# A change to a kernel

A Trainium2 kernel in raw Bass. Each change is traced through the code before it is run; then its result is given, and at the end why.

## The inputs

From the reference program:

~~~python
D_MODEL = 1024
BATCH = 1
SEQ = 1024
DEPTH = 1
DEC_BATCH = 8
DEC_SEQ = 8
PAST_LEN = 8192
PAGE_SIZE = 128
BRANCH_W = D_MODEL // 2
S5_W = BRANCH_W
S5_GROUP = 16
S5_GROUPS = S5_W // S5_GROUP
S5_STATE = 64
S5_DT_MIN = 1e-3
S5_DT_MAX = 1e-1
RWKV_W = BRANCH_W
RWKV_HEAD = 64
RWKV_HEADS = RWKV_W // RWKV_HEAD
DECAY_RANK = 64
ICLR_RANK = 64
GN_EPS = 64e-5
POOL_W = BRANCH_W
POOL_WINDOWS = (2, 4, 8, 16)
POOL_GROUPS = len(POOL_WINDOWS)
POOL_GW = POOL_W // POOL_GROUPS
POOL_BUF = max(POOL_WINDOWS) - 1
N_BRANCH = 3
RWKV_SHIFT_W = 3 * RWKV_W + DECAY_RANK + ICLR_RANK
IN_SIZES = (S5_W, S5_W, RWKV_SHIFT_W, RWKV_W, POOL_W, POOL_W, N_BRANCH * D_MODEL)
IN_W = sum(IN_SIZES)
IN_SPLITS = tuple(int(o) for o in np.cumsum(IN_SIZES)[:-1])
RWKV_SPLITS = tuple(int(o) for o in np.cumsum((RWKV_W, RWKV_W, RWKV_W, DECAY_RANK)))
NORM_EPS = 1e-6
kernel_name = "hybrid_s5_rwkv7_pool_gated_decoder_step"
~~~

The reference program's inputs, by name, type and shape:

~~~text
x_prompt: float32 [1, 1024, 1024]
x_sample: float32 [8, 8, 1024]
state_s5_re: float32 [1, 8, 32, 64]
state_s5_im: float32 [1, 8, 32, 64]
state_rwkv: float32 [1, 8, 8, 64, 64]
state_shift: float32 [1, 8, 1664]
state_pool: float32 [1, 8, 15, 512]
norm_pre: float32 [1, 1024]
norm_post: float32 [1, 1024]
w_in: float32 [1, 1024, 7296]
s5_lam_re: float32 [1, 32, 64]
s5_lam_im: float32 [1, 32, 64]
s5_log_dt: float32 [1, 32]
s5_b_re: float32 [1, 32, 64, 16]
s5_b_im: float32 [1, 32, 64, 16]
s5_c_re: float32 [1, 32, 16, 64]
s5_c_im: float32 [1, 32, 16, 64]
s5_d: float32 [1, 512]
s5_w_glu: float32 [1, 512, 512]
rwkv_mu: float32 [1, 1664]
rwkv_w0: float32 [1, 512]
rwkv_w_w2: float32 [1, 64, 512]
rwkv_a0: float32 [1, 512]
rwkv_w_a2: float32 [1, 64, 512]
rwkv_k_k: float32 [1, 512]
rwkv_k_a: float32 [1, 512]
rwkv_r_k: float32 [1, 8, 64]
rwkv_gn_w: float32 [1, 512]
rwkv_gn_b: float32 [1, 512]
pool_w: float32 [1, 4, 128, 128]
pool_scale: float32 [1, 512]
w_up_s5: float32 [1, 512, 1024]
w_up_rwkv: float32 [1, 512, 1024]
w_up_pool: float32 [1, 512, 1024]
w_o: float32 [1, 1024, 1024]
~~~

## The kernel

This version passes the check below. Parts that the changes do not touch are left out, as marked.

~~~python
from contextlib import ExitStack
import numpy as np
import concourse.bass as bass
from concourse import mybir
ALU = mybir.AluOpType
ACT = mybir.ActivationFunctionType
AX = mybir.AxisListType
F32 = mybir.dt.float32
F32R = mybir.dt.float32r
P = 128
D = 1024
KT = D // P
# ... lines 13 to 29 left out
CH = [(0, 384), (384, 384), (768, 320)]
# ... lines 31 to 57 left out
def phase_start(nc, io, e):
    with nc.semaphore("ident_made") as made, nc.semaphore("eps_made") as eps, nc.Block() as block:
# ... lines 60 to 78 left out
class Setup:
    def __init__(self, nc, io, e, ctx):
        sem = lambda n: ctx.enter_context(nc.semaphore(n))
        self.io, self.e = io, e
        self.rows = ctx.enter_context(nc.sbuf_tensor("vec_rows", [NVEC, P], F32))
        self.shift = ctx.enter_context(nc.sbuf_tensor("shift_rows", [NB, RB * P], F32))
        self.ps = ctx.enter_context(nc.psum_tensor("setup_ps", [P, 512], F32))
        self.ps2 = self.ps[:, HD:HD + RB * NB]
# ... lines 87 to 92 left out
        for name, (at, k) in VAT.items():
# ... lines 94 to 141 left out
    def tensor(self, pe):
        e, rows, shift, ps, ps2, loaded, flipped = self.e, self.rows, self.shift, self.ps, self.ps2, self.loaded, self.flipped
        n_loads = len(VECS) + 3
        pe.wait_ge(loaded, 16 * n_loads)
        pe.transpose(ps[:, 0:NVEC], rows[:, :], e.ident[0:NVEC, 0:NVEC]).then_inc(flipped, 1)
# ... lines 147 to 149 left out
    def vector(self, dve):
        e, ps, ps2, flipped, made = self.e, self.ps, self.ps2, self.flipped, self.made
        ch = Chain(dve, made)
        dve.wait_ge(flipped, 1 + RB)
        ch.after(dve.tensor_copy(e.vec[:, :], ps[:, 0:NVEC]))
        ch.after(dve.tensor_copy(e.shiftT.rearrange("p r b -> p (r b)"), ps2[:, 0:RB * NB]))
        ch.wait()
        at = VAT["k_a"][0]
        ch.after(dve.tensor_scalar(e.one_minus_ka[:, :], e.vec[:, at:at + 4], -1.0, 1.0, ALU.mult, ALU.add))
        ch.wait()
def phase_norm(nc, io, e):
    with ExitStack() as ctx:
        sem = lambda n: ctx.enter_context(nc.semaphore(n))
        sb = lambda n, s, d=F32: ctx.enter_context(nc.sbuf_tensor(n, s, d))
# ... lines 164 to 167 left out
        ps = [ctx.enter_context(nc.psum_tensor(f"hT{i}", [P, 512], F32)) for i in range(4)]
        sq_done, root_done, rs_done, xn_done, flipped, hi_done, lo_done = [sem(n) for n in (
            "sq_done", "root_done", "rs_done", "xn_done", "h_flipped", "hi_done", "lo_done")]
        tiles = [(t * P, P if t < TILES else NB * NS) for t in range(TILES + 1)]
        setup = Setup(nc, io, e, ctx)
        with nc.Block() as block:
# ... lines 174 to 185 left out
            def _(act):
                def hi(t):
                    at, n = tiles[t]
                    act.wait_ge(flipped, t + 1)
                    for q in range(2):
                        v = ps[2 * (t % 2) + q][:, :].rearrange("p (k t) -> p k t", k=4)[:, :, 0:n]
                        act.activation(e.h_hi[:, 4 * q:4 * q + 4, at:at + n], v, ACT.Copy).then_inc(hi_done, 1)
                def split(r):
                    act.wait_ge(e.w_loaded[r], 16)
                    act.activation(e.whi[r], e.wst[r], ACT.Copy).then_inc(e.w_hi, 1)
                def take(u):
                    act.wait_ge(e.p_mm, u + 1)
                    act.activation(chunked(e.proj_out[:, u, 1:1 + NT], 0, CH[0][1]), by_time(e.proj_ps[u][:, 0:CH[0][1]]), ACT.Copy).then_inc(e.p_ev, 1)
# ... lines 199 to 217 left out
            def _(pool):
                def lo(r):
                    pool.wait_ge(e.w_hi, r + 1)
                    pool.tensor_tensor(e.wlo[r], e.wst[r], e.whi[r].bitcast(F32), ALU.subtract).then_inc(e.w_lo, 1)
# ... lines 222 to 225 left out
            def _(dve):
                def lo(t):
                    at, n = tiles[t]
                    for q in range(2):
                        dve.wait_ge(hi_done, 2 * t + q + 1)
                        v = ps[2 * (t % 2) + q][:, :].rearrange("p (k t) -> p k t", k=4)[:, :, 0:n]
                        dve.tensor_tensor(e.h_lo[:, 4 * q:4 * q + 4, at:at + n], v,
                                          e.h_hi[:, 4 * q:4 * q + 4, at:at + n].bitcast(F32), ALU.subtract).then_inc(lo_done, 1)
                dve.wait_ge(g_loaded, 16)
                for t, (at, n) in enumerate(tiles):
                    dve.wait_ge(root_done, t + 1)
                    dve.reciprocal(rstd[0:n, t:t + 1], root[0:n, t:t + 1]).then_inc(rs_done, 1)
                    dve.wait_ge(rs_done, t + 1)
                    if t >= 2:
                        dve.wait_ge(flipped, t - 1)
                    dve.scalar_tensor_tensor(out=xn[0:n, t % 2, :], in0=xt[0:n, t % XR, :], scalar=rstd[0:n, t:t + 1],
                                             in1=gpre_row[0:n, :], op0=ALU.mult, op1=ALU.mult).then_inc(xn_done, 1)
                    if t >= 2:
                        lo(t - 2)
                lo(TILES - 1)
                lo(TILES)
                setup.vector(dve)
            @block.tensor
            def _(pe):
                def first_unit(piece):
                    u, part = divmod(piece, PIECES)
                    if part == 0:
                        pe.wait_ge(lo_done, 2 * 3)
                        pe.wait_ge(e.w_lo, u + 1)
                    w = CH[0][1]
                    for k in range(2 * part, 2 * part + 2):
                        mm = split_mm(pe, e.proj_ps[u][:, 0:w], e.whi[u][:, k], e.wlo[u][:, k], e.h_hi[:, k, 0:w], e.h_lo[:, k, 0:w], k == 0, k == KT - 1)
                    if part == PIECES - 1:
                        mm.then_inc(e.p_mm, 1)
                done = 0
                for t, (at, n) in enumerate(tiles):
                    pe.wait_ge(xn_done, t + 1)
                    if t >= 2:
                        pe.wait_ge(lo_done, 2 * (t - 1))
                    for k in range(KT):
                        mm = pe.transpose(ps[2 * (t % 2) + k // 4][:, (k % 4) * P:(k % 4) * P + n],
                                          xn[0:n, t % 2, k * P:(k + 1) * P], e.ident[0:n, 0:n])
                    mm.then_inc(flipped, 1)
                    for piece in range(done, UNITS_AFTER[t]):
                        first_unit(piece)
                    done = UNITS_AFTER[t]
                setup.tensor(pe)
# ... lines 273 to 278 stand in the diff
def chunked(row, at, w):
    return row.rearrange("p (s j) -> p s j", s=L5)[:, :, at // L5:(at + w) // L5]
def by_time(ps):
    return ps.rearrange("p (j s) -> p s j", s=L5)
def load_w(sp, io, e, n):
    b = (FIRST_BLOCKS + FILL_BLOCKS[:AHEAD])[n]
    sp.dma_start(e.wst[n % RW], io["w_in"][0, :, b * P:(b + 1) * P].rearrange("(k p) m -> p k m", p=P)).then_inc(e.w_loaded[n % RW], 16)
def split_mm(pe, out, whi, wlo, xhi, xlo, first, last):
    pe.matmul(out, whi, xhi, start=first, stop=False)
    pe.matmul(out, whi, xlo, start=False, stop=False)
    return pe.matmul(out, wlo, xhi, start=False, stop=last)
class S5Params:
    PARTS = (("pw", 2 * (L5 + 1) * G), ("wv", 2 * 10 * G), ("bt", 2 * G * GC), ("cst", 2 * G * GC), ("h0", 2 * NB * G), ("mag8", G))
    SIZE = sum(n for _, n in PARTS)
    def __init__(self, tile):
        at = 0
        for name, n in self.PARTS:
            v = tile[:, at:at + n]
            at += n
            if name == "pw":
                self.pw = v.rearrange("p (z s g) -> p z s g", z=2, g=G)
            elif name == "wv":
                self.wv = v.rearrange("p (z s g) -> p z s g", z=2, g=G)
            elif name == "bt":
                self.bt = v.rearrange("p (z g c) -> p z g c", z=2, c=GC)
            elif name == "cst":
                self.cst = v.rearrange("p (z g c) -> p z g c", z=2, c=GC)
            elif name == "h0":
                self.h0 = v.rearrange("p (z b g) -> p z b g", z=2, g=G)
            else:
                self.mag8 = v
class MakeParams:
    LOADS = 17
    def __init__(self, nc, io, ctx, room_a, room_b, room_c):
        sem = lambda n: ctx.enter_context(nc.semaphore(n))
        sb = lambda n, s, d=F32: ctx.enter_context(nc.sbuf_tensor(n, s, d))
        self.io = io
        self.tile = sb("par_tile", [P, S5Params.SIZE])
        self.v = S5Params(self.tile)
        at = 2 * G * GC
        self.crow = room_a[:, 0:at].rearrange("p (k q n) -> p k q n", k=2, q=4)
        self.braw = room_a[:, at:2 * at].rearrange("p (k g c) -> p k g c", k=2, g=G)
        self.tmp = room_b[:, 0:at]
        self.h0rows = room_b[:, at:at + 4 * P].rearrange("p (k q n) -> p k q n", k=2, q=2)
# ... lines 323 to 343 left out
    def tensor(self, pe, e):
        pe.wait_ge(self.loaded, 16 * self.LOADS)
        for q in range(2):
            pe.transpose(self.ps[0][:, q * G:(q + 1) * G], self.lam[:, q, :], e.ident[0:G, 0:G])
# ... lines 348 to 350 left out
        for k in range(2):
            for q in range(2):
                mm = pe.transpose(self.ps[1][:, (2 * k + q) * P:(2 * k + q + 1) * P], self.h0rows[:, k, q, :], e.ident)
# ... lines 354 to 358 left out
    def vector_take(self, dve):
        v = self.v
        dve.wait_ge(self.flipped, 1)
        dve.tensor_copy(self.lam_t.rearrange("p q g -> p (q g)"), self.ps[0][:, 0:2 * G]).then_inc(self.taken, 1)
        for z in range(2):
            dve.tensor_copy(v.cst[:, z].rearrange("p g c -> p (g c)"), self.c_ps[z][:, :]).then_inc(self.taken, 1)
        dve.tensor_copy(v.h0, self.ps[1][:, :].rearrange("p (k b g) -> p k b g", k=2, g=G)).then_inc(self.taken, 1)
    def vector(self, dve):
# ... lines 367 to 401 left out
        dve.sem_inc(self.angle, 1)
# ... lines 403 to 460 left out
        dve.sem_inc(self.made, 1)
# ... lines 462 to 465 left out
def phase_project(nc, io, e):
    blocks, R = FIRST_BLOCKS, RW
    n_it, L = len(blocks) // R, L5
    units = len(UNITS)
    with ExitStack() as ctx:
        sem = lambda n: nc.alloc_semaphore(name=n)
        sb = lambda n, s, d=F32: ctx.enter_context(nc.sbuf_tensor(n, s, d))
        wst, whi, wlo, w_loaded, hi_done, lo_done = e.wst, e.whi, e.wlo, e.w_loaded, e.w_hi, e.w_lo
        out, ps = e.proj_out, e.proj_ps
        Q = [ctx.enter_context(nc.psum_tensor(f"s5_ps{i}", [P, 512], F32)) for i in range(5)]
        stored = [sem(f"p_stored{i}") for i in range(R)]
        mm_done, ev_done, zero = e.p_mm, e.p_ev, sem("p_zero")
# ... lines 478 to 482 left out
        par.ps, par.c_ps = Q[0:2], Q[2:4]
# ... lines 484 to 509 left out
        with nc.Block() as block:
            @block.sync
            def _(sp):
                def store(n):
                    sp.wait_ge(ev_done, LAST_UNIT[n] + 1)
                    if n < WB:
                        sp.dma_start(e.u5_scr[:, n], out[:, n % R, 1:1 + NT].rearrange("p (s j) -> p s j", s=L)).then_inc(stored[n % R], 16)
                    else:
                        sp.dma_start(e.scratch[blocks[n]], out[:, n % R, :]).then_inc(stored[n % R], 16)
                def load_u5(b):
                    sp.wait_ge(stored[b % R], 16 * (b // R + 1))
# ... lines 521 to 534 left out
                for n in range(len(blocks) + R):
                    if R <= n < len(blocks) + AHEAD:
                        sp.wait_ge(lo_done, n - R + 1)
                        load_w(sp, io, e, n)
                    if n == len(blocks) + R - 1:
# ... lines 540 to 544 left out
                    if n >= R:
                        store(n - R)
# ... lines 547 to 552 left out
                for r in range(R):
# ... lines 554 to 557 left out
            def _(pool):
                ch = Chain(pool, ptab)
                for r in range(R):
# ... lines 561 to 568 left out
                def rotations(b, first, last):
# ... lines 570 to 585 left out
                    if last == 7:
                        ch.wait()
                        pool.sem_inc(rot_made, 1)
# ... lines 589 to 595 left out
                for n in range(R, len(blocks) + 2):
                    if n < len(blocks) + AHEAD:
                        pool.wait_ge(hi_done, n + 1)
                        pool.tensor_tensor(wlo[n % R], wst[n % R], whi[n % R].bitcast(F32), ALU.subtract).then_inc(lo_done, 1)
# ... lines 600 to 608 left out
                pool.wait_ge(lo_done, len(blocks) + AHEAD)
            @block.vector
            def _(dve):
# ... lines 612 to 628 left out
                def tables(b):
# ... lines 630 to 633 left out
                    dve.sem_inc(etab, 1)
# ... lines 635 to 637 left out
                    dve.sem_inc(dtab_made, 1)
# ... lines 639 to 648 left out
                def rotate_back(b, k):
# ... lines 650 to 659 left out
                    dve.sem_inc(hdone, 1)
                def forward(b, k):
# ... lines 662 to 668 left out
                    dve.sem_inc(x_used, 1)
# ... lines 670 to 690 left out
                dve.sem_inc(fins, 2)
            @block.tensor
            def _(pe):
                def project(u):
                    n, c = UNITS[u]
                    at, w = CH[c]
                    if c == 0:
                        pe.wait_ge(lo_done, n + 1)
                    pe.wait_ge(ev_done, u - 2)
                    for k in range(KT):
                        mm = split_mm(pe, ps[u % R][:, 0:w], whi[n % R][:, k], wlo[n % R][:, k], e.h_hi[:, k, at:at + w],
                                      e.h_lo[:, k, at:at + w], k == 0, k == KT - 1)
# ... lines 703 to 726 left out
                        pe.wait_ge(es2_sb, 4 * (b + 1))
                        if b == 0:
                            pe.wait_ge(par.taken, 4)
                    if at:
                        pe.wait_ge(x_used, at)
                    for z in range(2):
                        for q, g in enumerate(range(gr.start, gr.stop)):
                            mm = pe.matmul(Q[z][:, q * J5:(q + 1) * J5], es[:, z, g, :], u5[:, g, :], start=True, stop=True)
                    mm.then_inc(x_mm, 1)
                def turn(b, k):
                    gr, n, at = sub(b, k)
                    if at == 0:
                        pe.wait_ge(permd, 3)
                    pe.wait_ge(scan, GB * b + gr.stop)
                    if at:
                        pe.wait_ge(hdone, at)
                    pe.matmul(Q[2][:, 0:n * JP], perm[:, :], gsc[:, gr, :].rearrange("p g j -> p (g j)"), start=True, stop=True).then_inc(i_mm, 1)
                def outputs(b, k):
                    gr, n, at = sub(b, k)
                    if k == 0:
                        pe.wait_ge(toep_loaded, 16 * L * (b + 1))
                        pe.wait_ge(hz, 2 * (b + 1))
                    if at:
                        pe.wait_ge(y_sb, at)
                    pe.wait_ge(hdone, at + 1)
                    for q, g in enumerate(range(gr.start, gr.stop)):
                        o = Q[3][:, q * J5:(q + 1) * J5]
                        pe.matmul(o, toep[:, g, :], u5[:, g, :], start=True, stop=False)
                        mm = pe.matmul(o, dtab[:, g, 1:L + 1, :].rearrange("p t c -> p (t c)"), hprev[:, g, :], start=False, stop=True)
                    mm.then_inc(y_mm, 1)
                def s5(b, at):
                    if at in (3, 4):
                        flip(b, at - 3)
                    if at in (5, 6):
                        kernels(b, at - 5)
                    if at in (7, 8, 9):
                        inputs(b, at - 7)
                    if at in (8, 9, 10):
                        turn(b, at - 8)
                    if at in (9, 10, 11):
                        outputs(b, at - 9)
                def final_states():
                    pe.wait_ge(fins, 2)
                    pe.transpose(Q[0][0:G, 0:P], fin[:, :], e.ident).then_inc(finflip, 1)
# ... lines 771 to 776 stand in the diff
                    project(u)
                    if u == R:
# ... lines 779 to 784 stand in the diff
                    act.wait_ge(w_loaded[n % R], 16 * (n // R + 1))
                    act.activation(whi[n % R], wst[n % R], ACT.Copy).then_inc(hi_done, 1)
                def take(u):
                    n, c = UNITS[u]
                    at, w = CH[c]
                    if c == 0:
                        act.wait_ge(stored[n % R], 16 * (n // R))
                    act.wait_ge(mm_done, u + 1)
                    if n < WB:
                        act.activation(chunked(out[:, n % R, 1:1 + NT], at, w), by_time(ps[u % R][:, 0:w]), ACT.Copy).then_inc(ev_done, 1)
                    else:
                        act.activation(out[:, n % R, 1 + at:1 + at + w], ps[u % R][:, 0:w], ACT.Copy).then_inc(ev_done, 1)
                def take_es(b, h):
                    r = slice(4 * h, 4 * h + 4)
                    act.wait_ge(eflip, 2 * b + h + 1)
                    if h == 0 and b:
                        act.wait_ge(x_mm, 3 * b)
                    act.activation(es[:, 0, r, :], Q[4][:, :].rearrange("p (g n) -> p g n", g=4), ACT.Copy).then_inc(es_sb, 1)
                    act.wait_ge(es_sb, 2 * b + h + 1)
                    act.activation(es[:, 1, r, 0:HD], es[:, 0, r, HD:P], ACT.Copy, scale=-1.0).then_inc(es2_sb, 1)
                    act.activation(es[:, 1, r, HD:P], es[:, 0, r, 0:HD], ACT.Copy).then_inc(es2_sb, 1)
                def take_kernels(b, h):
                    act.wait_ge(kmm, 2 * b + h + 1)
                    act.activation(kt[:, 4 * h:4 * h + 4, :], Q[4][0:GC, :].rearrange("p (g n) -> p g n", g=4), ACT.Copy).then_inc(k_sb, 1)
                def take_y(b, k):
                    gr, n, at = sub(b, k)
                    if k == 0 and b:
                        act.wait_ge(y_st, 16 * L * b)
                    act.wait_ge(y_mm, at + 1)
                    act.activation(ycut[:, gr, :], Q[3][:, 0:n * J5].rearrange("p (g j) -> p g j", g=n), ACT.Copy).then_inc(y_sb, 1)
                def s5(b, at):
                    if at in (3, 4):
                        take_es(b, at - 3)
                    if at in (5, 6):
                        take_kernels(b, at - 5)
                    if at in (9, 10, 11):
                        take_y(b, at - 9)
                act.wait_ge(zero, R)
                for u in range(R, units):
                    if u == units - 1:
                        act.wait_ge(finflip, 2)
                        act.activation(fin_rows[:, :], Q[0][0:G, 0:P], ACT.Copy).then_inc(fin_sb, 1)
                        act.activation(s_rows[:, :, :], Q[1][:, 0:2 * P].rearrange("p (q n) -> p q n", q=2), ACT.Copy).then_inc(fin_sb, 1)
                    take(u)
                    if u == 6:
                        par.scalar(act)
                    if u >= FIRST_S5:
                        s5(*divmod(u - FIRST_S5, PER_BATCH))
                    if u in LAST_UNIT and LAST_UNIT.index(u) + R < len(blocks) + AHEAD:
                        split(LAST_UNIT.index(u) + R)
FILL_BLOCKS = ([B_S5Z + b for b in range(4)] + [B_RWZ + b for b in range(4)] + [B_PLZ + b for b in range(4)]
               + [B_GATE + b for b in range(24)])
# ... lines 837 to 845 stand in the diff
GLU0 = N_UNITS
UP0 = N_UNITS + 3 * WB
def pieces(i, stage_name):
    at = HEAD["end"] + i * BEFORE["end"]
    if i < TILES:
        return at + BEFORE[stage_name]
    return min(N_PIECES, at + BEFORE_SAMPLE.get(stage_name, N_PIECES))
UP_WEIGHTS = ("w_up_s5", "w_up_rwkv", "w_up_pool")
UPS = [(br, m, c) for br in range(3) for m in range(KT) for c in range(3)]
N_UP = len(UPS)
PAIR = 6
POOL_AT = (8, 10, 13, 15)
PROD = [((1, 2), 0), ((3, 5), 0), ((3, 5), 1), ((4, 0), 0)]
XB, TXB, XTB = (1, 2), (3, 5), (4, 0)
class Tile:
    def __init__(self, e, i, prompt):
        self.i, self.prompt = i, prompt
        self.T = P if prompt else NB * NS
        self.halves = (0, 1) if prompt else (0,)
        self.turned = slice(0, P) if prompt else slice(C, P)
        self.levels = 5 if prompt else 2
        self.strict = e.up_strict if prompt else e.s_strict
        self.incl = e.up_incl if prompt else e.s_incl
        self.keep = e.keep_p if prompt else e.keep_s
        self.step = C if prompt else NS
    def fv(self, t):
        return t[:, 0:4 * self.T].rearrange("p (b t) -> p b t", b=4)
def phase_rwkv(nc, io, e):
    with ExitStack() as ctx:
        sem = lambda n: nc.alloc_semaphore(name=n)
        sb = lambda n, s, d=F32: ctx.enter_context(nc.sbuf_tensor(n, s, d))
        wst, whi, wlo, stage = e.fw, e.fw_hi, e.fw_lo, sb("f_out", [P, 3, CH[0][1]])
        fps = [ctx.enter_context(nc.psum_tensor(f"f_ps{i}", [P, 512], F32)) for i in range(2)]
        fw_loaded = [sem(f"fw_loaded{i}") for i in range(2)]
        f_stored = [sem(f"f_stored{i}") for i in range(3)]
        fw_hi, fw_lo, f_mm, f_free = sem("fw_hi"), sem("fw_lo"), sem("f_mm"), sem("f_bank_free")
        tiles = ExitStack()
        sb = lambda n, s, d=F32: tiles.enter_context(nc.sbuf_tensor(n, s, d))
        raw, feats = sb("raw", [P, RB, P + 1]), sb("beta_kappa_rho", [P, 3, 4 * P])
        pm_all = sb("pm", [P, 2 * RB * P + 3 * P])
        pms = [pm_all[:, n * RB * P:(n + 1) * RB * P].rearrange("p (r t) -> p r t", t=P) for n in range(2)]
        fm = lambda n: sb(n, [P, 4 * P])[:, :]
        tw = sb("tw", [64, P])
        sg, av, cs, pr, pi, kk0, sq, nr, kk, kf, bonus, y_tile = (fm(n) for n in (
            "sg", "a_bC", "cs", "decay_prod", "decay_inv", "kk0_b", "sq_alpha", "norm_kC", "kk", "kf_gsq", "rk_bonus", "y_tile"))
        bb, bC, kC, alpha, bt = kk0, av, nr, sq, bonus
        beta, kappa, rho = (feats[:, n] for n in range(3))
        heads3 = lambda n: sb(n, [P, H, HD])[:, :, :]
        vt, bCt, kCt, yk, w_, nz, o_sb = (heads3(n) for n in ("v_t", "bC_t", "kC_t", "ak_v_o", "w_z", "neg_z", "o_sum"))
        o0 = yk
        ab, ak, rb, rk, tm, tt_, xm = (heads3(n) for n in ("ab_t", "ak_t", "rb_t", "rk_t", "t_m", "t_t", "x_m"))
        abm_all = sb("ab_levels", [P, 5, H, C])
        abm = [abm_all[:, n] for n in range(5)]
        s_a, s_b, s_d = e.s_a[:, :, :], sb("s_b", [P, 4, HD])[:, :, :], sb("s_decayed", [P, 4, HD])[:, :, :]
        gsum, gneg, gvar, groot, grs = (sb(n, [P, H]) for n in ("gsum", "gneg", "gvar", "groot", "grs"))
        tmp, cen = w_, o_sb
        gsq, on = kf.rearrange("p (h k) -> p h k", h=H), xm
        s0_rows = sb("s0_rows", [P, NB, 4, HD])[:, :, :, :]
        s0t = pm_all[:, RB * P:RB * P + NB * 4 * HD].rearrange("p (x b k) -> p x b k", x=NB, k=HD)
        s_out = s0t.rearrange("p x b k -> p (x b k)").rearrange("p (b j r) -> p b j r", b=4, j=4)
        vzm = [abm_all[:, 2 * r:2 * r + 2].rearrange("p n h k -> p (n h k)").rearrange("p (o x k) -> p o x k", o=2, x=NB) for r in range(2)]
        kCs, vz = kCt, vt
        ar = pi.rearrange("p (b x z s) -> p b x z s", b=4, x=NB, z=2)
        zo = kk.rearrange("p (z q s) -> p z q s", z=2, s=NS)
        s_new = s0_rows.rearrange("p x b k -> p (x b k)").rearrange("p (b x k) -> p b x k", b=4, x=NB)
        tiles.close()
        sb = lambda n, s, d=F32: ctx.enter_context(nc.sbuf_tensor(n, s, d))
        EX, ES_ = BUF + SEQ, BUF + NS
        act_y, u5, acc = e.early[:, WB:KT], e.early[:, KT + WB:2 * KT], e.early[:, KT:2 * KT]
        y5 = e.early[:, 0:WB].rearrange("p b (t j) -> p b t j", t=L5)
        w5 = e.early[:, KT:KT + 2].rearrange("p b t -> p (b t)")[:, 0:WB * W].rearrange("p (k m) -> p k m", m=W)
        gate5 = e.early[:, KT + 2:KT + 4].rearrange("p b t -> p (b t)")[:, 0:4 * CH[0][1]].rearrange("p (q t) -> p q t", q=4)
        gu, tail = sb("up_gu", [P, 2, CH[0][1]]), sb("rw_tail", [P, RB, 1 + NB * NS])
        tail9, old = sb("shift_cols", [P, RB, 1 + NB]), sb("pool_old", [NB * BUF, W])
        fresh, tail_p = sb("pool_fresh", [P, WB, NB * NS]), sb("pool_tail", [P, WB, BUF])
        pw, inv = sb("pool_weights", [P, WB, P]), sb("pool_inv", [P, WB, BUF])
        sb("gap0", [P, 80])
        ux, usx = sb("pool_ext", [P, 2, EX]), sb("pool_ext_s", [P, WB, NB, ES_])
        tail_s = sb("pool_tail_s", [P, WB, NB * BUF])
# ... lines 925 to 932 left out
        hi_of = (e.h_hi[:, 0:WB], yh, e.h_hi[:, 0:WB])
        lo_of = (e.h_hi[:, WB:KT], yl, e.h_hi[:, WB:KT])
# ... lines 935 to 944 left out
        Q = [ctx.enter_context(nc.psum_tensor(f"q{i}", [P, 512], F32)) for i in range(6)]
# ... lines 946 to 952 left out
        def vb(name, T, blocks=None):
# ... lines 954 to 963 left out
        up_banks = [fps[0], fps[1], Q[0], Q[1]]
# ... lines 965 to 970 left out
        with nc.Block() as block:
            @block.sync
            def _(sp):
# ... lines 974 to 991 left out
                def store(g):
                    for c, (at, n) in enumerate(CH):
# ... lines 994 to 1011 left out
                def load_gate(n):
                    br, m, c = UPS[n]
                    at, w = CH[c]
# ... lines 1015 to 1019 left out
                for g in range(n):
# ... lines 1021 to 1026 left out
                    if g == n - 1:
                        for r in range(3):
                            sp.wait_ge(f_stored[r], 16 * (n - 1))
                        sp.wait_ge(f_mm, N_UNITS)
# ... lines 1031 to 1056 left out
            def _(pool):
                def lo(g):
                    pool.wait_ge(fw_hi, g + 1)
                    pool.tensor_tensor(wlo[:, g % 2], wst[:, g % 2], whi[:, g % 2].bitcast(F32), ALU.subtract).then_inc(fw_lo, 1)
                pool.sem_inc(fw_lo, AHEAD)
# ... lines 1062 to 1066 left out
                def body(t):
# ... lines 1068 to 1079 left out
                    lo_until(pieces(i, "end"))
# ... lines 1081 to 1086 left out
                def merged_low(m):
                    pool.wait_ge(m_hi, m + 1)
                    pool.tensor_tensor(e.h_lo[:, m], acc[:, m], e.m_hi[:, m].bitcast(F32), ALU.subtract).then_inc(m_lo, 1)
                lo_until(HEAD["end"])
# ... lines 1091 to 1106 left out
            def _(act):
                def hi(g):
                    act.wait_ge(fw_loaded[g % 2], w_count(g))
                    act.activation(whi[:, g % 2], wst[:, g % 2], ACT.Copy).then_inc(fw_hi, 1)
                act.sem_inc(fw_hi, AHEAD)
                act.sem_inc(f_free, 2)
                done = [0]
                def evacuate_to(count):
                    while done[0] < count // PIECES:
                        u = done[0]
                        g, c = divmod(u, 3)
                        n = CH[c][1]
                        if g:
                            act.wait_ge(f_stored[c], 16 * g)
                        act.wait_ge(f_mm, u + 1)
                        act.activation(stage[:, c, 0:n], fps[u % 2][:, 0:n], ACT.Sigmoid if FILL_BLOCKS[g] >= B_GATE else ACT.Silu).then_inc(f_free, 1)
# ... lines 1123 to 1149 left out
                def body(t):
# ... lines 1151 to 1153 left out
                    def gelu_part(c):
                        at, n = CH[c]
# ... lines 1156 to 1159 left out
                    def gate_part(q):
                        n = CH[q // WB][1]
                        act.wait_ge(f_mm, GLU0 + q + 1)
                        if q >= 4:
                            act.wait_ge(out5, q - 3)
                        act.activation(gate5[:, q % 4, 0:n], fps[(GLU0 + q) % 2][:, 0:n], ACT.Sigmoid).then_inc(f_free, 1)
                    def high5(c):
                        at, n = CH[c]
# ... lines 1168 to 1238 left out
                    evacuate("ssq")
                    if t.prompt:
                        decays(Tile(e, i + 1, i + 1 < TILES))
                    evacuate("end")
# ... lines 1243 to 1266 left out
                def up_high(g):
                    act.wait_ge(f_mm, UP0 + PAIR * (g - N_FILL - 1))
                    hi(g)
                def pool_high(g):
                    act.wait_ge(f_mm, UP0 + 3 * KT)
# ... lines 1272 to 1287 left out
                evacuate_to(HEAD["lora"])
                gates(Tile(e, 0, True))
                evacuate_to(HEAD["ssq"])
                decays(Tile(e, 0, True))
                evacuate_to(HEAD["end"])
# ... lines 1293 to 1333 left out
            def _(dve):
# ... lines 1335 to 1401 left out
                def body(t):
# ... lines 1403 to 1406 left out
                    else:
# ... lines 1408 to 1411 left out
                        dve.sem_inc(ev["ar_sb"], 1)
# ... lines 1413 to 1476 left out
                    def inner5(c):
                        at, n = CH[c]
# ... lines 1479 to 1481 left out
                    def outer5(q):
                        c, m = divmod(q, WB)
                        at, n = CH[c]
# ... lines 1485 to 1487 left out
                    def low5(c):
                        at, n = CH[c]
                        dve.wait_ge(f_mm, GLU0 + WB * (c + 1))
# ... lines 1491 to 1570 left out
                def pool_block(g):
# ... lines 1572 to 1582 left out
                    dve.sem_inc(p_ready, 1)
                def pool_scale(g):
# ... lines 1585 to 1590 left out
                    for c, (at, n) in enumerate(CH):
# ... lines 1592 to 1597 left out
                def up(n):
                    br, m, c = UPS[n]
                    at, w = CH[c]
                    dve.wait_ge(f_mm, UP0 + n + 1)
# ... lines 1602 to 1664 left out
                        pool_block(2)
                    if b == 9:
                        level(3, 0)
                        level(3, 1)
                    if b == 10:
                        level(3, 2)
                        level(3, 3)
                    if b == 11:
                        pool_scale(2)
                        pool_block(3)
                    if b == 13:
                        pool_scale(3)
            @block.tensor
            def _(pe):
                mm_ = pe.matmul
                one = dict(start=True, stop=True)
                def sample_state():
                    pe.wait_ge(ev["s0_loaded"], 16)
                    pe.wait_ge(ev["s_sb"], 2 * TILES)
                    pe.wait_ge(ev["o0_sb"], 2 * TILES)
                    pe.wait_ge(ev["gates"], 8 * TILES + 8)
                    pe.wait_ge(ev["floor"], TILES + 1)
                    rows = s0_rows.rearrange("p x b k -> p (x b) k")
                    for r, bank in enumerate((0, 3, 4, 5)):
                        for q in range(8):
                            for par in (0, 1):
                                h0 = slice(HD * par, HD * par + HD)
                                mm = mm_(Q[bank][h0, q * HD:(q + 1) * HD], rows[h0, 8 * r + q, :], e.ident[h0, h0], **one)
                        mm.then_inc(ev["s0_mm"], 1)
                def lora(t):
                    i, T = t.i, t.T
                    pe.wait_ge(ev["tanh"], i + 1)
                    pe.wait_ge(ev["pm"], i + 1)
                    if i:
                        pe.wait_ge(ev["o0_sb"], 2 * i)
                        pe.wait_ge(ev["nz_sb"], 2 * i)
                    for b in range(4):
                        mm_(Q[0][:, b * T:(b + 1) * T], e.lora_w[0:64, b * P:(b + 1) * P], tw[:, 0:T], **one)
                        mm = mm_(Q[3][:, b * T:(b + 1) * T], e.lora_w[64:128, b * P:(b + 1) * P], pms[i % 2][64:128, 12, 0:T], **one)
                    mm.then_inc(ev["lora_mm"], 1)
                def norms(t):
                    i, T = t.i, t.T
                    pe.wait_ge(ev["sq"], i + 1)
# ... lines 1708 to 1714 stand in the diff
                        r, (at, n) = (u // 3) % 2, CH[u % 3]
                        if part == 0:
                            if u % 3 == 0:
                                pe.wait_ge(fw_lo, u // 3 + 1)
                            pe.wait_ge(f_free, u + 1)
                        for k in range(2 * part, 2 * part + 2):
                            mm = split_mm(pe, fps[u % 2][:, 0:n], whi[:, r, k], wlo[:, r, k], e.h_hi[:, k, at:at + n],
                                          e.h_lo[:, k, at:at + n], k == 0, k == KT - 1)
                        if part == PIECES - 1:
                            mm.then_inc(f_mm, 1)
                        issued[0] += 1
                def glu(q):
                    c, m = divmod(q, WB)
                    at, n = CH[c]
                    if q == 0:
                        pe.wait_ge(w5_loaded, 16)
                    if m == 0:
                        pe.wait_ge(gelu, c + 1)
                    pe.wait_ge(f_free, GLU0 + q + 1)
                    for k in range(WB):
                        mm = mm_(fps[(GLU0 + q) % 2][:, 0:n], w5[:, k, m * P:(m + 1) * P], act_y[:, k, at:at + n], start=k == 0, stop=k == WB - 1)
                    mm.then_inc(f_mm, 1)
                def up(n):
                    br, m, c = UPS[n]
                    at, w = CH[c]
                    g = N_FILL + n // PAIR
                    if n % PAIR == 0:
                        pe.wait_ge(fw_lo, g + 1)
                    if n < 3:
                        pe.wait_ge(f_free, UP0 + 2)
                        pe.wait_ge(lo5, c + 1)
                    if bank_free(n):
                        pe.wait_ge(gated, bank_free(n))
                    if n == FIRST4:
                        pe.wait_ge(ev["y_out"], TILES + 1)
                        pe.wait_ge(ev["so_sb"], 4)
                    if n == 3 * KT:
                        pe.wait_ge(r_lo, WB)
                    if n == 6 * KT:
                        pe.wait_ge(p_lo, WB)
                    for k in range(WB):
                        kk_ = WB * (m % 2) + k
                        mm = split_mm(pe, up_banks[up_bank(n)][:, 0:w], whi[:, g % 2, kk_], wlo[:, g % 2, kk_], hi_of[br][:, k, at:at + w],
                                      lo_of[br][:, k, at:at + w], k == 0, k == WB - 1)
                    mm.then_inc(f_mm, 1)
# ... lines 1760 to 1788 left out
                def pool_products(g):
# ... lines 1790 to 1793 left out
                    for c, (at, n) in enumerate(CH):
# ... lines 1795 to 1798 left out
                def body(t):
# ... lines 1800 to 1895 left out
                    if t.prompt:
# ... lines 1897 to 1931 left out
                        fill("lora")
                        lora(after)
                        fill("ssq")
# ... lines 1935 to 2000 left out
                    fill("ON")
# ... lines 2002 to 2005 left out
                    if t.prompt:
                        fill("end")
                fill_to(HEAD["lora"])
                lora(Tile(e, 0, True))
                fill_to(HEAD["ssq"])
                norms(Tile(e, 0, True))
                fill_to(HEAD["end"])
# ... lines 2013 to 2030 left out
def phase_out(nc, io, e):
    with ExitStack() as ctx:
        sem = lambda n: ctx.enter_context(nc.semaphore(n))
        sb = lambda n, s, d=F32: ctx.enter_context(nc.sbuf_tensor(n, s, d))
        wst = sb("wo", [P, 2, D])
        whi, wlo = sb("wo_hi", [P, KT, D], F32R), sb("wo_lo", [P, KT, D], F32R)
# ... lines 2037 to 2040 left out
        ps = [ctx.enter_context(nc.psum_tensor(f"out_ps{i}", [P, 512], F32)) for i in range(8)]
# ... lines 2042 to 2047 left out
        with nc.Block() as block:
# ... lines 2049 to 2071 left out
            def _(pool):
                for k in range(KT):
                    pool.wait_ge(w_hi, k + 1)
                    pool.tensor_tensor(wlo[:, k], wst[:, k % 2], whi[:, k].bitcast(F32), ALU.subtract).then_inc(w_lo, 1)
            @block.tensor
            def _(pe):
                def products(t, k):
                    at, n = tiles[t]
                    for h in range(2):
                        d = slice(512 * h, 512 * h + 512)
                        mm = split_mm(pe, ps[2 * (t % 4) + h][0:n, :], e.m_hi[:, k, at:at + n], e.h_lo[:, k, at:at + n],
                                      whi[:, k, d], wlo[:, k, d], k == 0, k == KT - 1)
# ... lines 2084 to 2094 left out
            def _(act):
                for k in range(KT):
                    act.wait_ge(w_loaded[k % 2], 16 * (k // 2 + 1))
                    act.activation(whi[:, k], wst[:, k % 2], ACT.Copy).then_inc(w_hi, 1)
                for t, (at, n) in enumerate(tiles):
                    act.wait_ge(mm_done, t + 1)
                    for h in range(2):
                        if t or h:
                            act.wait_ge(sq, 2 * t + h)
                        act.activation(junk[0:n, :], ps[2 * (t % 4) + h][0:n, :], ACT.Square, accum_out=ss[0:n, h, t:t + 1]).then_inc(sq, 1)
# ... lines 2105 to 2107 left out
            def _(dve):
                dve.wait_ge(g_loaded, 16)
                for t, (at, n) in enumerate(tiles):
# ... lines 2111 to 2115 left out
                    if t >= 2:
                        dve.wait_ge(y_stored[t % 2], 16 * (t // 2))
                    for h in range(2):
                        d = slice(512 * h, 512 * h + 512)
                        dve.scalar_tensor_tensor(out=yt[0:n, t % 2, d], in0=ps[2 * (t % 4) + h][0:n, :], scalar=rstd[0:n, t:t + 1],
                                                 in1=gpost[0:n, d], op0=ALU.mult, op1=ALU.mult).then_inc(normed, 1)
                    dve.wait_ge(x_loaded[t % 2], 16 * (t // 2 + 1))
                    dve.wait_ge(normed, 2 * t + 2)
                    dve.tensor_tensor(yt[0:n, t % 2], yt[0:n, t % 2], xt[0:n, t % 2], ALU.add).then_inc(summed, 1)
def build(nc, io, outs):
    e = Env()
    e.outs = outs
    dram = lambda n, s: nc.dram_tensor(n, s, F32).ap()
    e.scratch = dram("projected", (NIN, P, NT + 1))
    e.y_scr = dram("y_branches", (3, P, WB, NT))
    e.u5_scr = dram("s5_u_chunks", (P, WB, L5, J5))
    e.y5_scr = dram("s5_y_chunks", (P, WB, L5, J5))
    with ExitStack() as ctx:
        sb = lambda n, s, d=F32: ctx.enter_context(nc.sbuf_tensor(n, s, d))
        e.ident = sb("ident", [P, P])[:, :]
        e.vec = sb("vec", [P, NVEC])
        e.eps = sb("eps", [P, 2])
        e.s_a = sb("s_a", [P, 4, HD])
        with ExitStack() as rctx:
            sb = lambda n, s, d=F32: rctx.enter_context(nc.sbuf_tensor(n, s, d))
            e.ones_bd = sb("ones_bd", [P, P])[:, :]
            e.lv = sb("level_masks", [P, 5, C])[:, :, :]
            e.eye2 = sb("eye_halves", [P, C])[:, :]
            e.up_strict = sb("up_strict", [P, C])[:, :]
            e.up_incl = sb("up_incl", [P, C])[:, :]
            e.pair_st = sb("pair_st", [P, C])[:, :]
            e.s_strict = sb("s_strict", [P, C])[:, :]
            e.s_incl = sb("s_incl", [P, C])[:, :]
            e.keep_p = sb("keep_p", [P, WB * P])[:, :]
            e.keep_s = sb("keep_s", [P, WB * NB * NS])[:, :]
            e.seq_of = sb("seq_of", [P, NB])[:, :]
            e.one_minus_ka = sb("one_minus_ka", [P, 4])
            e.shiftT = sb("shiftT", [P, RB, NB])[:, :, :]
            e.lora_w = sb("lora_w", [P, W])
            with nc.sbuf_tensor("early", [P, 2 * KT, NT], F32) as e.early:
                pass
            e.h_hi = sb("h_hi", [P, KT, NT], F32R)
            e.h_lo = sb("h_lo", [P, KT, NT], F32R)
            fctx = ExitStack()
            e.fw, e.fw_hi, e.fw_lo = (fctx.enter_context(nc.sbuf_tensor(n, [P, 2, KT, P], d)) for n, d in (
                ("fw", F32), ("fw_hi", F32R), ("fw_lo", F32R)))
            with ExitStack() as pctx:
                sbp = lambda n, s, d=F32: pctx.enter_context(nc.sbuf_tensor(n, s, d))
                semp = lambda n: pctx.enter_context(nc.semaphore(n))
                e.wst, e.whi, e.wlo = ([x[:, 0], x[:, 1], sbp(n, [P, KT, P], d)[:, :, :]] for x, n, d in (
                    (e.fw, "w3", F32), (e.fw_hi, "w3_hi", F32R), (e.fw_lo, "w3_lo", F32R)))
                e.proj_out = sbp("proj_out", [P, RW, NT + 1])
                e.s5_rooms = [sbp(n, [P, k]) for n, k in (("s5_es", 2 * GB * P), ("s5_rot", 2 * GB * JP), ("s5_scan", GB * JP))]
                e.par = MakeParams(nc, io, pctx, *e.s5_rooms)
                e.proj_ps = [pctx.enter_context(nc.psum_tensor(f"proj_ps{i}", [P, 512], F32)) for i in range(RW)]
                e.p_mm, e.p_ev = semp("p_mm"), semp("p_ev")
                e.w_loaded, e.w_hi, e.w_lo = [semp(f"pw_loaded{i}") for i in range(RW)], semp("pw_hi"), semp("pw_lo")
                with ExitStack() as nctx:
                    e.xt, e.gpre_row = (nctx.enter_context(nc.sbuf_tensor(n, s, F32, side="right")) for n, s in (
                        ("xt", [P, XR, D]), ("gpre_row", [P, D])))
                    e.x_loaded, e.g_loaded = [semp(f"x_loaded{i}") for i in range(XR)], semp("g_loaded")
                    phase_start(nc, io, e)
                    phase_norm(nc, io, e)
                with nc.cleanup_on_exit():
                    phase_project(nc, io, e)
            with nc.sbuf_tensor("merged_hi", [P, KT, NT], F32R, side="right") as e.m_hi:
                pass
            with nc.cleanup_on_exit():
                phase_rwkv(nc, io, e)
            fctx.close()
            with nc.sbuf_tensor("merged_hi_kept", [P, KT, NT], F32R, side="right"):
                phase_out(nc, io, e)
_INS = (
    "x_prompt",
    "x_sample",
    "state_s5_re",
    "state_s5_im",
    "state_rwkv",
    "state_shift",
    "state_pool",
    "norm_pre",
    "norm_post",
    "w_in",
    "s5_lam_re",
    "s5_lam_im",
    "s5_log_dt",
    "s5_b_re",
    "s5_b_im",
    "s5_c_re",
    "s5_c_im",
    "s5_d",
    "s5_w_glu",
    "rwkv_mu",
    "rwkv_w0",
    "rwkv_w_w2",
    "rwkv_a0",
    "rwkv_w_a2",
    "rwkv_k_k",
    "rwkv_k_a",
    "rwkv_r_k",
    "rwkv_gn_w",
# ... lines 2217 to 2254 left out
~~~

## The check

Each version is built for the chip and then run in the instruction-level simulator with its race detector on. The run must end, and the outputs must be finite and agree with the reference within bounds. A version can fail by a data race, a semaphore race, a deadlock, NaN or inf, wrong values, a read of memory that it has not written, or a refusal by the build. The simulator fills memory that was never written with NaN and refuses most reads of bytes that still belong to an earlier tile.

## Change 1, to the kernel above

~~~diff
--- before.py
+++ after.py
@@ -273,6 +273,7 @@
 FIRST_BLOCKS = [B_S5X + b for b in range(4)] + [B_RW + b for b in range(RB)] + [B_PLX + b for b in range(4)]
 RW = 3
 AHEAD = 2
+CARRIED = 2
 UNITS_AFTER = (0, 0, 0, 0, 1, 3, 5, 7, 12)
 UNITS = [(n, 0) for n in range(RW)] + [(n, c) for n in range(RW) for c in (1, 2)] + [(n, c) for n in range(RW, len(FIRST_BLOCKS)) for c in range(3)]
 LAST_UNIT = [max(u for u, (m, c) in enumerate(UNITS) if m == n) for n in range(len(FIRST_BLOCKS))]
@@ -771,6 +772,14 @@
                     for q in range(2):
                         mm = pe.transpose(Q[1][:, q * P:(q + 1) * P], snew[:, 4 * q:4 * q + 4, :].rearrange("p b g -> p (b g)"), e.ident)
                     mm.then_inc(finflip, 1)
+                def carried(u):
+                    n, (at, w), q = len(blocks), CH[u], (units + u) % R
+                    if u == 0:
+                        pe.wait_ge(lo_done, n + 1)
+                    pe.wait_ge(ev_done, units + u - 2)
+                    for k in range(KT):
+                        split_mm(pe, ps[q][:, 0:w], whi[n % R][:, k], wlo[n % R][:, k], e.h_hi[:, k, at:at + w], e.h_lo[:, k, at:at + w],
+                                 k == 0, k == KT - 1)
                 for u in range(R, units):
                     if u == units - 1:
                         final_states()
@@ -779,6 +788,8 @@
                         par.tensor(pe, e)
                     if u >= FIRST_S5:
                         s5(*divmod(u - FIRST_S5, PER_BATCH))
+                for u in range(CARRIED):
+                    carried(u)
             @block.scalar
             def _(act):
                 def split(n):
@@ -837,9 +848,9 @@
 PIECES = 4
 BEFORE = {"turn": 5, "A": 8, "T": 10, "X0": 12, "XT0": 14, "X1": 16, "XT1": 18, "X2": 20, "XT2": 22, "X3": 24, "XT3": 26,
           "X4": 28, "XT4": 28, "Z0": 30, "W0": 30, "S0": 32, "Z1": 33, "W1": 33, "S1": 35, "O": 36, "lora": 37, "ssq": 40,
-          "ON": 42, "end": 48}
+          "ON": 42, "end": 47}
 BEFORE_SAMPLE = {"turn": 8, "A": 16, "T": 24}
-HEAD = {"lora": 12, "ssq": 20, "end": 24}
+HEAD = {"lora": 20, "ssq": 28, "end": 32}
 N_FILL = len(FILL_BLOCKS)
 N_PIECES = N_FILL * 3 * PIECES
 N_UNITS = N_FILL * 3
@@ -1708,7 +1719,8 @@
                     if i:
                         pe.wait_ge(ev["s_sb"], 2 * i)
                     mm_(Q[5][:, 0:4 * T], e.ones_bd, sq[:, 0:4 * T], **one).then_inc(ev["ssq_mm"], 1)
-                issued = [0]
+                pe.sem_inc(f_mm, CARRIED)
+                issued = [CARRIED * PIECES]
                 def fill_to(count):
                     while issued[0] < count:
                         u, part = divmod(issued[0], PIECES)
~~~

### Trace

1. The hunks in order.
 - `CARRIED = 2` is a new constant.
 - `carried(u)` is added to the tensor queue of `phase_project`: it reads `whi[0]`, `wlo[0]`, `h_hi`, `h_lo`, writes `ps[q]`, waits on `lo_done` and `ev_done`, and increments nothing.
 - A loop calls it twice after the last `s5`.
 - `BEFORE["end"]` goes from 48 to 47; `HEAD` goes from 12/20/24 to 20/28/32.
 - In `phase_rwkv` the tensor queue adds `pe.sem_inc(f_mm, CARRIED)`, and `issued` starts at 8 instead of 0.

2. Which weights does `carried` multiply? There are 4 + 13 + 4 = 21 blocks, so n = 21 and n % 3 = 0. `load_w` with n = 21 takes `(FIRST_BLOCKS + FILL_BLOCKS[:AHEAD])[21]`, the first fill block, into `e.wst[0]`. `e.whi[0]` is `e.fw_hi[:, 0]`. The replaced fill unit 0 used `whi[:, r, k]` with r = (0 // 3) % 2 = 0, the same tensor, slot and k. Unit 1 has the same r. The widths `CH[0]` and `CH[1]` are 384 and 384, as `CH[u % 3]` gives.

3. Is that weight ready? `pe.wait_ge(lo_done, n + 1)` asks for 22. Pool's loop runs n from 3 to 22 and increments for n = 21, giving 22. That subtraction waits on `hi_done` 22, from `split(21)` after `take` of block 18's last unit. The load waits `lo_done >= 19`. None of this needs `carried`, which is last on its queue, so no cycle forms. A later write to slot 0 would need n = 24, while both the loads and the splits stop below 23. The slot stays intact.

4. Which banks, and are they free? `units` = 63, so q is 0 for u = 0 and 1 for u = 1. Bank 0 was last used by unit 60 (60 % 3 = 0). The wait `ev_done >= 61` covers units 0 to 60 evacuated. For u = 1 the wait is 62, covering unit 61 on bank 1. Unit 62 uses `ps[2]` and may still be read by `take`; that is another bank. Each group starts with `k == 0`, and a group's 24 products finish before the other group begins, in another bank, so no written-bits are cleared midway. Operands are the same F32R types and shapes as in `project`.

5. Do the sums sit where `phase_rwkv` reads them? The tensors `proj_ps0..2` are the first PSUM tensors printed in `build`, one 2 KiB bank each; phase_norm's four and `setup_ps` come after, making eight. After `pctx` closes, `f_ps0` and `f_ps1` are the first PSUM tensors of `phase_rwkv`. A stack-like allocator gives them banks 0 and 1, and fill unit u uses `fps[u % 2]`: 0 and 1. No printed instruction writes PSUM between the phases.

6. Could the read under a new name be refused? The bytes are written as `proj_ps0` and read as `f_ps0`, in `act.activation(stage[:, c, 0:n], fps[u % 2][:, 0:n], ...)`. The check refuses bytes that still belong to an earlier tile. These are raw tensors rather than pool tiles, and `e.early` and `e.m_hi` are used after their contexts have closed, so allocation lifetime alone is not enforced. Ownership by last writer cannot be excluded from the printed lines. This remains the riskiest point.

7. Is the read ordered after the products? The matmuls carry no increment. The Trainium skill's PSUM page warns that a sequencer-only increment can fire while a matmul is in flight, and names a drain as a proper barrier. `pe.sem_inc(f_mm, CARRIED)` is such an increment, so by itself it signals nothing. Between the two stand the end of one `nc.Block()`, the exit of `cleanup_on_exit()`, which resets semaphores, and the start of the next block. If that boundary drains the engines, the order holds. Pool's closing `pool.wait_ge(lo_done, len(blocks) + AHEAD)` does show care about the last increment; a wait or an explicit drain is also what a clear of that semaphore would require. The boundary's code is not printed.

8. Counting `f_mm` by hand. The increment brings it to 2. Scalar's evacuation of u = 0 waits for 1, of u = 1 for 2. Tensor's first fill is pieces 8 to 11, unit 2: part 0, u % 3 = 2, no `fw_lo` wait, `f_free >= 3`. Scalar starts `f_free` at 2 and the evacuation of unit 0 makes it 3. Unit 2 ends with `f_mm` = 3. The last unit, 107, makes it 108 = `N_UNITS`, as the sync queue expects; `GLU0` and `UP0` waits keep their values. Unit 2 reads fill block 0, complete from the earlier phase; skipping `fw_lo >= 1` loses nothing beyond what that phase boundary gives.

9. The schedule constants. Eight prompt tiles: 32 + 8 × 47 = 408, and formerly 24 + 8 × 48 = 408. The sample tile then starts unchanged and reaches 432 = `N_PIECES` at `"T"`. Within a tile, 42 then 47 stays monotone.

10. Can the longer head lock up? `fill_to(20)` issues units 2, 3 and 4 before `lora`; unit 4 needs `f_free >= 5`, and scalar evacuates five units (20 // 4) before `gates`. Unit 3's evacuation needs `f_stored[0] >= 16`, from `store(0)`. `fill_to(28)` reaches unit 6, which needs `fw_lo >= 3`: `hi(2)` on scalar and `lo(2)` on Pool. Pool's first task is `lo_until(HEAD["end"])`; its body is left out. With the former argument 24 and two blocks already credited, the call is useful only if it runs ahead of the count, which would include block 2. Tile ends such as 79 are no longer multiples of 12; the rounding there is likewise left out. No printed line makes a cycle.

11. Weighing. Slots, banks, chunk widths and every printed count agree. The riskiest new access is scalar's read of `fps[0]` and `fps[1]`, whose contents come from the previous block under other names. Its order rests on the block boundary, and the bank reuse on `ps[q]` and `fps[u % 2]` both selecting banks 0 and 1. A data race or refused read there is the main alternative, with a stall in the unseen `lo_until` behind it. The forecast is a pass, with moderate confidence.

Verdict before the run: it passes the check (chance of passing: 64 in 100).

### Result

The version read memory that it had not written, or went out of bounds.

~~~text
RuntimeError: Attempt to read data for psum tensor f_ps0 (id: 14) accessed memory that's potentially conflicting with
  - proj_ps0 (line 2182, 
~~~

## Why change 1 failed

Another version passed the same check. Against the failing version:

~~~diff
--- before.py
+++ after.py
@@ -886,7 +886,7 @@
         sem = lambda n: nc.alloc_semaphore(name=n)
         sb = lambda n, s, d=F32: ctx.enter_context(nc.sbuf_tensor(n, s, d))
         wst, whi, wlo, stage = e.fw, e.fw_hi, e.fw_lo, sb("f_out", [P, 3, CH[0][1]])
-        fps = [ctx.enter_context(nc.psum_tensor(f"f_ps{i}", [P, 512], F32)) for i in range(2)]
+        fps = e.fps
         fw_loaded = [sem(f"fw_loaded{i}") for i in range(2)]
         f_stored = [sem(f"f_stored{i}") for i in range(3)]
         fw_hi, fw_lo, f_mm, f_free = sem("fw_hi"), sem("fw_lo"), sem("f_mm"), sem("f_bank_free")
@@ -2171,6 +2171,7 @@
             fctx = ExitStack()
             e.fw, e.fw_hi, e.fw_lo = (fctx.enter_context(nc.sbuf_tensor(n, [P, 2, KT, P], d)) for n, d in (
                 ("fw", F32), ("fw_hi", F32R), ("fw_lo", F32R)))
+            e.fps = [fctx.enter_context(nc.psum_tensor(f"f_ps{i}", [P, 512], F32)) for i in range(2)]
             with ExitStack() as pctx:
                 sbp = lambda n, s, d=F32: pctx.enter_context(nc.sbuf_tensor(n, s, d))
                 semp = lambda n: pctx.enter_context(nc.semaphore(n))
@@ -2179,7 +2180,7 @@
                 e.proj_out = sbp("proj_out", [P, RW, NT + 1])
                 e.s5_rooms = [sbp(n, [P, k]) for n, k in (("s5_es", 2 * GB * P), ("s5_rot", 2 * GB * JP), ("s5_scan", GB * JP))]
                 e.par = MakeParams(nc, io, pctx, *e.s5_rooms)
-                e.proj_ps = [pctx.enter_context(nc.psum_tensor(f"proj_ps{i}", [P, 512], F32)) for i in range(RW)]
+                e.proj_ps = e.fps + [pctx.enter_context(nc.psum_tensor("proj_ps", [P, 512], F32))]
                 e.p_mm, e.p_ev = semp("p_mm"), semp("p_ev")
                 e.w_loaded, e.w_hi, e.w_lo = [semp(f"pw_loaded{i}") for i in range(RW)], semp("pw_hi"), semp("pw_lo")
                 with ExitStack() as nctx:
~~~

The message names a read of `f_ps0` that meets bytes belonging to `proj_ps0`. `carried(0)` writes its products into `ps[0]`, that is `e.proj_ps[0]`, a tensor entered on `pctx`. That context closes before `phase_rwkv`, which allocates `f_ps0` and `f_ps1` anew. With issued units starting at 2, nothing writes `fps[0]` or `fps[1]` before the scalar queue runs `act.activation(stage[:, c, 0:n], fps[u % 2][:, 0:n], ...)` for u = 0. The first access under the new name is thus a read of bytes last written under the old one. The rule is the check's: it refuses a read of bytes that still belong to an earlier tile; the message shows that it reaches raw PSUM tensors too. Before the change, units 0 and 1 were written through `fps` first.

The repair allocates `f_ps0` and `f_ps1` once on `fctx`, which outlives both phases, builds `e.proj_ps` from them plus one further bank, and sets `fps = e.fps`. Writer and reader then share one tensor, so the reliance on two allocations landing alike is gone; the arithmetic is unchanged.

On a chip names do not exist: the PSUM page says that data persists even across executes. If the banks coincide, as the message indicates for `f_ps0`, the values would probably be right; the order across the block boundary is not printed, and no chip run was made.

The trace in hindsight. Step 6 asked the right question and then left it open: "Ownership by last writer cannot be excluded from the printed lines." It leaned on raw tensors not being pool tiles, though the check states the refusal without such a limit. Its precedent was also unsound: `e.early` and `e.m_hi` are used through their own handles after closing, which shows that a closed handle may be used, not that bytes written through one handle may be read through another. The printed lines settle it: `e.proj_ps` on `pctx`, a new `nc.psum_tensor(f"f_ps{i}", ...)` in `phase_rwkv`, and no write to it before unit 0 is read. Step 5 found that the banks coincide, and counted it as a point in favour.

Step 10 is loose: in the former kernel the head's 24 pieces were blocks 0 and 1, and the new 32, of which 8 are carried, end with units 2 to 7 issued here, reaching block 2. It closed without the body of `lo_until`; the repair touches none of those counts, and that version passed.

To carry over. When a change carries PSUM results from one phase to the next, check that writer and reader use the same tensor allocation, not merely the same bank; under this check a newly allocated PSUM tensor must be written under its own name before it is read.
